# A change to a kernel

A Trainium2 kernel in raw Bass. Each change is traced through the code before it is run; then its result is given, and at the end why.

## The inputs

From the reference program:

~~~python
D_MODEL = 1024
BATCH = 1
SEQ = 256
DEPTH = 1
MIX_WIDTH = D_MODEL
MOBA_HEAD_DIM = 64
MOBA_WIDTH = MIX_WIDTH // 2
MOBA_HEADS = MOBA_WIDTH // MOBA_HEAD_DIM
MOBA_BLOCK = 256
MOBA_TOPK = 3
MOBA_Q_CHUNK = 64
GDN_HEAD_DIM = 128
GDN_WIDTH = MIX_WIDTH - MOBA_WIDTH
GDN_HEADS = GDN_WIDTH // GDN_HEAD_DIM
GDN_CONV = 4
GDN_CHUNK = 64
N_GROUPS = 4
EXPERTS_PER_GROUP = 8
EXPERT_TOPK = 2
EXPERT_FF = D_MODEL // 4
RMS_EPS = 1e-6
IN_SPLITS = (MOBA_WIDTH, MOBA_WIDTH, MOBA_WIDTH, 3 * GDN_WIDTH, GDN_WIDTH, GDN_HEADS, GDN_HEADS)
IN_PROJ_WIDTH = 3 * MOBA_WIDTH + 4 * GDN_WIDTH + 2 * GDN_HEADS
GRID_W = 64
CTX_LEN = 256
HEAD_DIM = 64
A_HEADS = 8
A_KV_HEADS = 2
A_WINDOW = 128
A_BLOCK = 128
B_HEADS = 8
NA_MAX_KH = 8
NA_KW = 16
NA_ROW_BLOCK = 2
A_WIDTH = A_HEADS * HEAD_DIM
A_KV_WIDTH = A_KV_HEADS * HEAD_DIM
B_WIDTH = B_HEADS * HEAD_DIM
MIX_WIDTH_2 = A_WIDTH + B_WIDTH
IN_COLS = A_WIDTH + 2 * A_KV_WIDTH + 3 * B_WIDTH
N_MOD = 6
ROPE_BASE = 10000.0
EPS = 1e-6
def setup_inputs(seed=0):
    out = dict(first_inputs(seed))
    for name, value in second_inputs(seed + 1).items():
        if name != "x":
            out[name + "_2"] = value
    return out
def setup_inputs(seed=0):
    import zlib
    import numpy as np
    out = dict(_drawn_inputs(seed))
    spreads = {}
    factors = {'gdn_norm': 3.549,
     'final_norm': 2.919,
     'b_mod_2': 3.455,
     'norm1_g_2': 6.725,
     'qn_a_2': 8.0,
     'kn_a_2': 8.0,
     'sink_a_2': 8.0,
     'qn_b_2': 8.0,
     'kn_b_2': 8.0,
     'rpb_b_2': 25.646,
     'on_a_2': 13.955,
     'on_b_2': 19.901,
     'norm2_g_2': 3.933}
    for name, (base, spread) in spreads.items():
        noise = np.random.default_rng([zlib.crc32(name.encode()), seed]).standard_normal(out[name].shape)
        drawn = base * np.exp(spread * noise) if base else spread * noise
        out[name] = __import__('jax').numpy.asarray(drawn.astype(out[name].dtype))
    for name, factor in factors.items():
        out[name] = (out[name] * factor).astype(out[name].dtype)
    return out
~~~

## The kernel

This version passes the check below. Parts that the changes do not touch are left out, as marked.

~~~python
from contextlib import ExitStack
import concourse.bass as bass
import numpy as np
from concourse import mybir
F32 = mybir.dt.float32
F32R = mybir.dt.float32r
I32 = mybir.dt.int32
ALU = mybir.AluOpType
ACT = mybir.ActivationFunctionType
AX = mybir.AxisListType.X
P = 128
T = 256
NB = T // P
# ... lines 14 to 20 left out
GH, GD = 4, 128
# ... lines 22 to 31 left out
AH, BH, HD = 8, 8, 64
# ... lines 33 to 46 left out
def constants():
# ... lines 48 to 83 left out
    put("columns", np.where(ok, 0.0, -BIG).reshape(NB, P, T).transpose(1, 0, 2).reshape(P, NB * T))
# ... lines 85 to 102 left out
def two_blocks(nc, consts, where, i, out):
    with ExitStack() as ctx:
        def sb(name, shape, dt=F32):
            return ctx.enter_context(nc.sbuf_tensor(name, shape, dt))
        def sem(name):
            return ctx.enter_context(nc.semaphore(name))
        C = sb("consts", [P, consts.shape[1]])
        def c(name):
            a, n = where[name]
            return C[:, a:a + n]
# ... lines 113 to 159 left out
        Wc = ar(0, NB * GH, HB)
        BTm = ar(17956, 2, NB * GH, HB)
        qk, v_nat, z = ar(4096, 8, T), ar(6144, NB, 512), ar(7168, NB, 512)
        g = ar(8192, GQKV, T)
        convin = ar(11264, GQKV, T + 3)
        bv, DU, PT = ar(11264, NB, GH, P), ar(12288, NB, GH, P), ar(13312, NB, GH, P)
        sq = ar(14372, 8, T)
        Xc, Yc, Y = ar(14372, NB * GH, HB), ar(14884, NB * GH, HB), ar(15396, NB, GH, P)
        BTc, BTx = ar(16420, NB * GH, HB), ar(16932, NB * GH, HB)
        kdec, S1, R = ar(17444, GH, P), ar(17956, GH, P), ar(18468, GH, P)
        o = ar(18980, NB, GH, P)
        mS, mE, mP = ar(20004, 2, 384), ar(20772, 2, 384), ar(21540, 2, 384)
        mixT = ar(22308, 8, T)
        mp = ar(24356, 2, 512)
        rows = ar(25636, P)
        padr = ar(25764, 1024)
        gbc = ar(26788, 2, D)
        xslot = ar(0, 4, SLOT)
        h2, xT = ar(8192, NB, D), ar(20004, KD, T)
        XT = ar(12288, KD, P)
        sg, hid, hidT, CT = ar(13312, FF), ar(13568, FF), ar(13824, FF), ar(14080, NB * P)
        Pd, PdC = ar(14336, NB, EPG, SLOTS), ar(14592, NB, EPG, SLOTS)
        Ysb = ar(14848, 2, 512)
        posall, comball = ar(15872, NB, ROUNDS * NE), ar(16384, NB, ROUNDS * NE)
        ffn_bc, fin_bc = ar(16896, D), ar(17920, D)
        rt = ar(18944, 1024)
        sqc, sqx = ar(8192, NB, D), ar(22180, NB, D)
        hnc, hTc = ar(12288, NB, D), ar(22176, KD, T)
        cA = ar(24224, NB, 256)
        cB = ar(20004, NB, 1024)
        cw, cw_ka = ar(16896, KD, CTX_W), ar(10240, KD, 256)
        first_places = {4: (xjunk[:].rearrange("p a b -> p (a b)"), ar(24480, 1024)), 5: (ar(14848, 1024), ar(15872, 1024)), 6: (ar(20004, 1024), ar(21028, 1024)),
                        7: (ar(13312, 1024), ar(25636, 1024))}
        hTx = ar(0, KD, T)
        E2, PT2 = ar(24740, 4, 512), ar(22052, 4, 512)
        sqo, sqs = ar(4096, 2, 4, P), ar(5120, 4, P)
        oT, h3T = ar(2048, KD, T), ar(0, KD, T)
        hnx = ar(4096, NB, D)
        xgain = ar(24736, NB, D)
        pA = ar(8192, NB, 768)
        pB = ar(9728, NB, 1536)
        keys_a, qaT, keys_b, qbT = ar(15360, 1, 2 * T), ar(15872, 4, T), ar(16896, 4, 2 * T), ar(18944, 4, T)
        kaT, kcaT, kbT, kcbT = keys_a[:, :, 0:T], keys_a[:, :, T:2 * T], keys_b[:, :, 0:T], keys_b[:, :, T:2 * T]
        o_scaled, share_cols, share_rows = ar(5632, 512), ar(12800, AH, HD), ar(13312, 512)
        bias = (ar(6144, BH, T), ar(0, BH, T))
        sq_kca, sq_kcb, sq_rows = ar(16384, NB, 128), ar(15360, NB, 512), ar(14336, NB, 512)
        t0, t1 = ar(12800, 512), ar(13312, 512)
        fhid, fsg = ar(6144, 2, 512), ar(7168, 2, 512)
        tabs = ar(13824, 4, NB, HD)
        grows = ar(17444, NB, 512)
        PSV = [ctx.enter_context(nc.psum_tensor(f"psv{n}", [P, 512], F32)) for n in range(3)]
        PSA = [ctx.enter_context(nc.psum_tensor(f"psa{n}", [P, 512], F32)) for n in range(3)]
        PSX = [ctx.enter_context(nc.psum_tensor(f"psx{n}", [P, 512], F32)) for n in range(2)]
        rpb_pad = nc.dram_tensor("rpb_pad", (BH, 1024), F32, kind="Internal").ap()
        out_sum_ready, out_sum_added = sem("out_sum_ready"), sem("out_sum_added")
        tokens_gained = sem("tokens_gained")
        route_gained, logits_ready = map(sem, ("route_gained", "logits_ready"))
        halves_scaled, parts_squared = sem("halves_scaled"), sem("parts_squared")
        s_ident, s_const, s_gain, s_gate, s_rows, s_small, s_wr = map(sem, ("s_ident", "s_const", "s_gain", "s_gate", "s_rows", "s_small", "s_wr"))
        s_x = [sem(f"s_x{b}") for b in range(NB)]
        s_ctx, s_fin_bc, s_ffn_bc, s_out = map(sem, ("s_ctx", "s_fin_bc", "s_ffn_bc", "s_out"))
        s_pad0, s_pad1, s_pad2, s_bias_rows, bias_done = map(sem, ("s_pad0", "s_pad1", "s_pad2", "s_bias_rows", "bias_done"))
        v_ready, v_free, a_ready, a_free = map(sem, ("v_ready", "v_free", "a_ready", "a_free"))
        mod_ready, mod_copied = sem("mod_ready"), sem("mod_copied")
        power_req, power_done, dve_chain, act_chain = map(sem, ("power_req", "power_done", "dve_chain", "act_chain"))
        moe_unit_used, moe_onehots_picked = sem("moe_unit_used"), sem("moe_onehots_picked")
        ctx_landed, ctx_ready, ctx_copied = map(sem, ("ctx_landed", "ctx_ready", "ctx_copied"))
        ctx_a_landed, ctx_a_ready, ctx_a_copied = map(sem, ("ctx_a_landed", "ctx_a_ready", "ctx_a_copied"))
        unit_landed = [sem(f"unit_landed{n}") for n in range(NS)]
        expert_landed = [sem(f"expert_landed{n}") for n in range(MU)]
        first_landed = {n: sem(f"first_landed{n}") for n in first_places}
        squares_done, rows_normed, pad_done, silu_done, conv_done, qk_squares_done, qk_normed = map(
            sem, ("squares_done", "rows_normed", "pad_done", "silu_done", "conv_done", "qk_squares_done", "qk_normed"))
        log_decay_done, decay_rows_done, decay_exp_done, decay_arg_done, decay_done, csil_ready, csil_done, softplus_req, softplus_done = map(
            sem, ("log_decay_done", "decay_rows_done", "decay_exp_done", "decay_arg_done", "decay_done", "csil_ready", "csil_done", "softplus_req",
                  "softplus_done"))
        corner_zeroed, s_swapped = sem("corner_zeroed"), sem("s_swapped")
        level_masked, moba_values_done, moba_values_copied = map(sem, ("level_masked", "moba_values_done", "moba_values_copied"))
        moba_max_done, moba_exp_done, moba_probs_done, delta_out_done, first_block_done = map(
            sem, ("moba_max_done", "moba_exp_done", "moba_probs_done", "delta_out_done", "first_block_done"))
        route_exp_req, route_exp_done, chosen_done, trips_ready = map(
            sem, ("route_exp_req", "route_exp_done", "chosen_done", "trips_ready"))
        moe_onehots_done, moe_tokens_ready, moe_tokens_copied, moe_scatter_ready, moe_scatter_copied, moe_gate_up_done, moe_silu_done, moe_hidden_done, moe_hidden_turned, moe_hidden_copied, moe_down_done, moe_down_copied, moe_sums_ready, moe_sums_added = map(
            sem, ("moe_onehots_done", "moe_tokens_ready", "moe_tokens_copied", "moe_scatter_ready", "moe_scatter_copied", "moe_gate_up_done", "moe_silu_done", "moe_hidden_done", "moe_hidden_turned", "moe_hidden_copied", "moe_down_done",
                  "moe_down_copied", "moe_sums_ready", "moe_sums_added"))
        scores2_done, exps2_done, turned2_done, probs2_copied, heads_squared = map(sem, ("scores2_done", "exps2_done", "turned2_done", "probs2_copied", "heads_squared"))
        upper_done, lower_done, columns_split = map(sem, ("upper_done", "lower_done", "columns_split"))
        gates_projected, gates_copied = sem("gates_projected"), sem("gates_copied")
        in1_upper_done, in1_lower_done = sem("in1_upper_done"), sem("in1_lower_done")
        in2_upper_done, in2_lower_done, in2_unit_used, tokens_upper_done, tokens_split = map(
            sem, ("in2_upper_done", "in2_lower_done", "in2_unit_used", "tokens_upper_done", "tokens_split"))
        last_gate_summed, last_gate_added = sem("last_gate_summed"), sem("last_gate_added")
        rows2_squared, rows2_summed, heads_turned, heads_copied = map(
            sem, ("rows2_squared", "rows2_summed", "heads_turned", "heads_copied"))
        qk2_normed, max2_done, sink_exp_done, values2_done, values2_copied = map(
            sem, ("qk2_normed", "max2_done", "sink_exp_done", "values2_done", "values2_copied"))
        sinks_shifted, shares_ready, heads_scaled, heads_summed = map(
            sem, ("sinks_shifted", "shares_ready", "heads_scaled", "heads_summed"))
        sums2_ready, halves_ready, halves_added = map(sem, ("sums2_ready", "halves_ready", "halves_added"))
        mlp_gate_summed, mlp_up_summed = sem("mlp_gate_summed"), sem("mlp_up_summed")
        mlp_bank_ready, mlp_down_done, mlp_gate_done, mlp_hidden_done, mlp_sum_done, result_done = map(
            sem, ("mlp_bank_ready", "mlp_down_done", "mlp_gate_done", "mlp_hidden_done", "mlp_sum_done", "result_done"))
        ss = col[:, 0:2]
        rstd = col[:, 4:6]
        both_ss, both_rstd = col[:, 0:4], col[:, 4:8]
        gab = col[:, 8:24].rearrange("p (b n) -> p b n", b=NB)
        beta = col[:, 24:32].rearrange("p (b n) -> p b n", b=NB)
        gl = col[:, 32:40].rearrange("p (b n) -> p b n", b=NB)
        Gc = col[:, 40:48].rearrange("p (b n) -> p b n", b=NB)
        gam = col[:, 48:56].rearrange("p (b n) -> p b n", b=NB)
        bgam = col[:, 56:60]
        nbeta = col[:, 60:68].rearrange("p (b n) -> p b n", b=NB)
        kd_arg, kd = col[:, 68:72], col[:, 72:76]
        gt = col[:, 76:100].rearrange("p (n b k) -> p n b k", n=3, b=NB)
        alog = col[:, 100:104]
        mmax = col[:, 104:108]
        msum = col[:, 108:112]
        minv = col[:, 112:116]
        ssg = col[:, 116:124]
        rsg = col[:, 132:140]
        nm2 = col[:, 144:176]
        rs2 = col[:, 176:208]
        den = col[:, 208:240]
# ... lines 283 to 413 left out
        def _(pe):
# ... lines 415 to 952 left out
            def turn_heads(name, src_of, heads):
                nonlocal nt
                pe.wait_ge(qk2_normed, NORMED[name])
                for cp in range(0, len(heads), 2):
# ... lines 957 to 959 left out
                    for m, cc in enumerate(heads[cp:cp + 2]):
# ... lines 961 to 979 left out
            def scores2(p):
                steps = []
                for n in (2 * p, 2 * p + 1):
# ... lines 983 to 985 left out
                    if kind == 1 and h == 0:
                        pe.wait_ge(bias_done, b + 1)
# ... lines 988 to 991 left out
                    else:
                        r0 = HD * (h % 2)
                        st = [(bank[:], qbT[r0:r0 + HD, h // 2, b * P:(b + 1) * P], keys_b[r0:r0 + HD, h // 2, :], True, False)]
                        for m in range(2):
                            i0, o0 = GRID * (m ^ n % 2), GRID * m
                            st.append((bank[o0:o0 + GRID, 0:T], c("flip")[i0:i0 + GRID, i0:i0 + GRID],
                                       bias[b][i0:i0 + GRID, h, :], False, True))
# ... lines 999 to 1163 left out
        def _(sp):
# ... lines 1165 to 1173 left out
            for name, src in (("attn", v("attn_norm").rearrange("l (c p) -> (l c) p", p=P)),
# ... lines 1175 to 1185 left out
                if src.shape[1] == HD:
                    sp.dma_start(rows[r0:r0 + 1, :].rearrange("a (t d) -> a t d", t=2),
                                 src.unsqueeze(1).broadcast_to((1, 2, HD))).then_inc(s_rows, 16)
# ... lines 1189 to 1196 left out
            sp.dma_start(head4[:, 0, :], v("A_log").broadcast_to((P, 4))).then_inc(s_small, 16)
            sp.dma_start(head4[:, 1, :], v("dt_bias").broadcast_to((P, 4))).then_inc(s_small, 16)
            for n, name in enumerate(("qn_a_2", "kn_a_2", "qn_b_2", "kn_b_2")):
                sp.dma_start(qkn[:, n, :], v(name).broadcast_to((P, HD))).then_inc(s_small, 16)
            sp.dma_start(sink[:], v("sink_a_2").broadcast_to((P, AH))).then_inc(s_small, 16)
            for which in range(2):
                c0 = (2 + 3 * which) * D
                sp.dma_start(gbc[:, which, :], v("b_mod_2")[:, c0:c0 + D].broadcast_to((P, D))).then_inc(s_gate, 16)
# ... lines 1205 to 1212 left out
            load_expert_unit(sp, 10, 0)
            stream(NPRE - 4, NPRE)
            sp.wait_ge(delta_out_done, 1)
            load_expert_unit(sp, 8, 0)
            load_expert_unit(sp, 11, 0)
            sp.dma_start(cw_ka, w_in2[:, 512:768].rearrange("(k p) n -> p k n", p=P)).then_inc(ctx_a_landed, 16)
            def ctx_columns(c0):
                return w_in2[:, bass.ds(c0, CTX_W)].rearrange("(k p) n -> p k n", p=P)
            def ring_place_free(n):
                sp.wait_ge(*freed[NPRE - NS + n])
            for n in range(4):
                ring_place_free(n)
                load_expert_unit(sp, n, 0)
            sp.wait_ge(v_ready, at["delta"])
            sp.wait_ge(delta_out_done, 1)
            load_first_place(sp, 5)
            sp.wait_ge(v_ready, at["mod", MOD_LAST - 1])
            sp.wait_ge(s_pad2, 16)
            load_first_place(sp, 4)
            for n in first_places:
                ring_place_free(n)
                load_expert_unit(sp, n, EPG)
            sp.wait_ge(logits_ready, 1)
            load_first_place(sp, 6)
            sp.wait_ge(a_ready, at["context turned"])
            load_first_place(sp, 7)
            def expert_slot_free(n, t):
                if n in (KD + 1, KD + 3):
                    sp.wait_ge(moe_down_done, 2 * t - 1 if n == KD + 1 else 2 * t)
                elif 4 <= n < KD:
                    sp.wait_ge(moe_gate_up_done, t)
                else:
                    sp.wait_ge(moe_unit_used, 3 * t + ({KD: -1, KD + 2: 0}[n] if n >= KD else -2))
            for n in range(MU):
                if n == EPG:
                    sp.dma_start(cw, ctx_columns(CTX_C0 + CTX_W)).then_inc(ctx_landed, 16)
                if n not in first_places:
                    expert_slot_free(n, 1)
                    load_expert_unit(sp, n, EPG)
            sp.wait_ge(trips_ready, 1)
            trips = value_trips(sp)
            first_expert, first_column = sp.alloc_register("first_expert"), sp.alloc_register("first_column")
            with sp.Fori(2, trips) as t:
                sp.reg_mov(first_expert, (t & (PASSES - 1)) * EPG)
                e0 = sp.snap(first_expert, min_val=0, max_val=NE - EPG)
                sp.reg_mov(first_column, (t & (PASSES - 1)) * CTX_W + CTX_C0)
                c0 = sp.snap(first_column, min_val=CTX_C0, max_val=CTX_C0 + (PASSES - 1) * CTX_W)
                for n in range(MU):
                    expert_slot_free(n, t)
                    load_expert_unit(sp, n, e0)
                    if n == EPG:
                        sp.dma_start(cw, ctx_columns(c0)).then_inc(ctx_landed, 16)
            sp.wait_ge(moe_gate_up_done, trips)
            sp.dma_start(cw, ctx_columns(CTX_C0)).then_inc(ctx_landed, 16)
            def bias_rows(b):
                for r2 in range(2):
                    for odd in range(2):
                        src = bass.AP(tensor=rpb_pad.tensor, offset=(7 - 2 * b - r2) * GRID + 1024 * odd,
                                      ap=[[1, GRID], [2048, BH // 2], [1, T]])
                        p0 = GRID * (r2 ^ odd)
                        heads = bias[b][p0:p0 + GRID].rearrange("p (m v) t -> p v m t", v=2)[:, odd]
                        sp.dma_start(heads, src).then_inc(s_bias_rows, 16)
            for n, (ncols, src) in enumerate(post):
                if n - NS >= len(freed2):
                    return
                if n >= NS:
                    sp.wait_ge(*freed2[n - NS])
                sp.dma_start(slot_view(NPRE + n, ncols, src), src).then_inc(unit_landed[(NPRE + n) % NS], 16)
                if n == NS - 1:
                    sp.wait_ge(moe_sums_added, 4 * trips)
                    bias_rows(0)
                if n == NS:
                    sp.wait_ge(tokens_split, NB)
                    bias_rows(1)
            for m in range(2 * NB):
                b, half = divmod(m, 2)
                sp.wait_ge(result_done, m + 1)
                sp.dma_start(out[0, b * P:(b + 1) * P, half * 512:half * 512 + 512],
                             xres[:, b, half * 512:half * 512 + 512]).then_inc(s_out, 16)
            sp.wait_ge(s_out, 16 * 2 * NB)
        @block.scalar
        def _(act):
            na = 0
            nch = 0
            def link(ins):
                nonlocal nch
                nch += 1
                ins.then_inc(act_chain, 1)
                act.wait_ge(act_chain, nch)
            def a_take():
                nonlocal na
                na += 1
                act.wait_ge(a_ready, na)
                return PSA[(na - 1) % 3]
            v = lambda name: i[name]
            act.dma_start(C[:, 0:FIRST], i["consts"][:, 0:FIRST]).then_inc(s_ident, 16)
            def squares(src, dst):
                for b in range(NB):
                    act.activation(dst[:, b, :], src[:, b, :], ACT.Square, accum_out=ss[:, b:b + 1]).then_inc(squares_done, 1)
            def turned(dst, scale=None, shift=None, pairs=(1, 3)):
                for kp in pairs:
                    bank = a_take()
                    for kk in range(2):
                        k = 2 * kp + kk
                        b_ = bank[:, kk * T:(kk + 1) * T]
                        if scale is None:
                            ins = act.activation(dst[:, k, :], b_, ACT.Copy)
                        elif shift is None:
                            ins = act.activation(dst[:, k, :], b_, ACT.Copy, scale=scale[:, k:k + 1])
                        else:
                            ins = act.activation(dst[:, k, :], b_, ACT.Identity, scale=scale[:, k:k + 1],
                                                 bias=shift[:, k:k + 1])
                    ins.then_inc(a_free, 1)
            for b in range(NB):
                act.wait_ge(s_x[b], 16)
                act.activation(hn[:, b, :], xres[:, b, :], ACT.Square, accum_out=ss[:, b:b + 1]).then_inc(squares_done, 1)
            act.wait_ge(v_free, 1)
            turned(hT, vc[:, ROWS["attn"]:ROWS["attn"] + KD])
            act.wait_ge(a_free, na)
            act.wait_ge(v_free, 3)
            act.activation(row_parts[:, 0], hT, ACT.Copy).then_inc(in1_upper_done, 1)
            def upper1(j):
                n = IN1[j]
# ... lines 1336 to 1381 left out
            for n in range(4):
                bank = a_take()
                act.activation(sq[:, 2 * n:2 * n + 2, :], bank[:].rearrange("p (c t) -> p c t", c=2), ACT.Sqrt,
                               scale=(float(GD) if n < 2 else 1.0),
                               bias=(c("epsq") if n < 2 else c("epsk"))).then_inc(a_free, 1)
            act.wait_ge(softplus_req, 1)
            link(act.activation(gt[:, 1, :, :], gt[:, 1, :, :], ACT.Exp, scale=-1.0))
            act.activation(gt[:, 1, :, :], gt[:, 1, :, :], ACT.Ln, bias=c("ones")[:, 0:1])
# ... lines 1390 to 1443 left out
            def moba_exp(h):
# ... lines 1445 to 1447 left out
                for b in range(NB):
                    s0, n = b * P, (b + 1) * P
                    ins = act.activation(mE[:, h % 2, s0:s0 + n], mS[:, h % 2, s0:s0 + n], ACT.Exp,
                                         bias=mmax[:, 2 * (h % 2) + b:2 * (h % 2) + b + 1],
# ... lines 1452 to 1468 left out
            act.dma_start(ffn_bc, v("ffn_norm").broadcast_to((P, D))).then_inc(s_ffn_bc, 16)
# ... lines 1470 to 1478 left out
            act.dma_start(fin_bc, v("final_norm").unsqueeze(0).broadcast_to((P, D))).then_inc(s_fin_bc, 16)
# ... lines 1480 to 1492 left out
            act.wait_ge(s_pad2, 16)
# ... lines 1494 to 1546 left out
            def turned_block(dst, b, scale, shift=None):
                bank = a_take()
                for kk in range(4):
# ... lines 1550 to 1553 left out
                    else:
                        ins = act.activation(d_, b_, ACT.Identity, scale=scale[:, k:k + 1], bias=shift[:, k:k + 1])
# ... lines 1556 to 1634 left out
            def exps2(n):
# ... lines 1636 to 1639 left out
                act.activation(E2[:, n % 4, :], SB[n % 4][:], ACT.Exp, bias=nm2[:, stat(n):stat(n) + 1],
# ... lines 1641 to 1692 left out
        def _(dve):
# ... lines 1694 to 1736 left out
            def heads(v, n=GH):
                return v.rearrange("p (h j) -> p h j", h=n)
            def spread(v, n):
                return v.unsqueeze(2).broadcast_to((P, v.shape[1], n))
# ... lines 1741 to 1783 left out
            dtb = head4[:, 1, :].unsqueeze(1).broadcast_to((P, NB, 4))
# ... lines 1785 to 1788 left out
            vec.tensor_tensor(wr[:], wr[:], vc[:, ROWS["ffn"]:ROWS["ffn"] + KD].unsqueeze(2).broadcast_to((P, KD, NR)),
# ... lines 1790 to 1801 left out
            vec.scalar_tensor_tensor(gl[:], gt[:, 0], -1.0, alog.unsqueeze(1).broadcast_to((P, NB, 4)),
# ... lines 1803 to 1821 left out
            def mod_cols(n):
# ... lines 1823 to 1828 left out
                else:
                    vec.tensor_tensor(modT[:, 4 * n:4 * n + 4, :], bank[:, 0:8].rearrange("p (k r) -> p k r", k=4),
                                      bcol[:, 4 * n:4 * n + 4].unsqueeze(2).broadcast_to((P, 4, 2)),
                                      ALU.add).then_inc(v_free, 1)
            for b in range(NB):
                bank = v_take()
                if b == 0:
                    dve.wait_ge(log_decay_done, 2)
                    last = heads(bank[:])[:, :, P - 1]
# ... lines 1838 to 1846 left out
            for b in range(NB):
                bank = v_take()
                vec.tensor_tensor(bv[:, b], heads(bank[:]), spread(beta[:, b, :], P), ALU.mult).then_inc(v_free, 1)
            bank = v_take()
            dve.wait_ge(decay_exp_done, 2)
            vec.tensor_tensor(kdec[:], heads(bank[:]), spread(kd, P), ALU.mult).then_inc(v_free, 1)
            dve.wait_ge(decay_done, 1)
            for b in range(NB):
                bank = v_take()
                for dst, r0, c0 in ((BTc, 0, 0), (BTc, HB, HB), (BTx, 0, HB)):
                    ins = vec.tensor_tensor(dst[r0:r0 + HB, b * GH:(b + 1) * GH, :], heads(bank[:])[r0:r0 + HB, :, c0:c0 + HB],
# ... lines 1858 to 1860 left out
                vec.tensor_tensor(PT[:, b], heads(bank[:]), DU[:, b], ALU.mult).then_inc(v_free, 1)
            def level_w(n):
                outs = [v_take()[:, 0:4 * HB].rearrange("p (k j) -> p k j", k=4) for _ in range(2)]
                scale = nbeta.rearrange("p b n -> p (b n)")
                if n == LEVELS - 1:
                    for odd in range(2):
                        def every_second(v):
                            return v.rearrange("p (k two) -> p two k", two=2)[:, odd]
                        by = every_second(scale)[HB:P].unsqueeze(2).broadcast_to((HB, 4, HB))
# ... lines 1870 to 1920 left out
            vec.tensor_copy(u[:, 0], heads(bank[:])).then_inc(v_free, 1)
            bank = v_take()
            vec.tensor_copy(S1[:], heads(bank[:])).then_inc(v_free, 1)
            bank = v_take()
            vec.tensor_copy(o[:, 0], heads(bank[:])).then_inc(v_free, 1)
# ... lines 1926 to 1932 left out
            vec.tensor_tensor(o[:, 1], heads(bank[:]), spread(gam[:, 1, :], P), ALU.mult).then_inc(v_free, 1)
            bank = v_take()
            vec.tensor_copy(u[:, 1], heads(bank[:])).then_inc(v_free, 1)
# ... lines 1936 to 1938 left out
            vec.tensor_tensor(o[:, 1], o[:, 1], heads(bank[:]), ALU.add).then_inc(v_free, 1)
# ... lines 1940 to 2000 left out
            def over(v, n):
                return v.unsqueeze(2).broadcast_to((P, NB, n))
# ... lines 2003 to 2019 left out
            for b in range(NB):
                ins = vec.scalar_tensor_tensor(picked[:, b], gw[:, b].unsqueeze(2).broadcast_to((P, NG, EG)), gmw[:, b:b + 1],
# ... lines 2022 to 2039 left out
            g4 = goh.unsqueeze(3).broadcast_to((P, NB, NG, EG))
            vec.tensor_tensor(sel[:], g4, s8.unsqueeze(2).broadcast_to((P, NB, NG, EG)), ALU.mult).then_inc(chosen_done, 1)
            dve.wait_ge(power_done, ROUTE_POWER)
            for b in range(NB):
                vec.scalar_tensor_tensor(ex[:, b, 0:NG], logits[:, b, 0:NG], gm[:, b:b + 1],
                                         rstd[:, b:b + 1].broadcast_to((P, NG)), ALU.subtract, ALU.mult)
# ... lines 2046 to 2052 left out
            slots = c("slots").rearrange("p (e s) -> p e s", e=EPG).unsqueeze(1).broadcast_to((P, NB, EPG, SLOTS))
            for b in range(NB):
                ins = vec.scalar_tensor_tensor(Pd[:, b], pos[:, b, 0:EPG].unsqueeze(2).broadcast_to((P, EPG, SLOTS)), -1.0,
# ... lines 2056 to 2074 left out
            link(vec.tensor_tensor(comb[:], g4, wi.unsqueeze(2).broadcast_to((P, NB, NG, EG)), ALU.mult))
            combs = comb.rearrange("p b g e -> p b (g e)")
            mG, mHT, mSc = PSV[1], PSV[2], (PSX[1], PSV[0])
            def onehots(t, ready):
                now = posall[:, :, bass.ds(t * EPG, EPG)].unsqueeze(3).broadcast_to((P, NB, EPG, SLOTS))
                dve.wait_ge(moe_scatter_ready, ready)
                vec.tensor_tensor(Pd[:], now, slots, ALU.is_equal).then_inc(moe_onehots_picked, 1)
            def weighted(v, t):
                dve.wait_ge(moe_onehots_picked, t + 1)
                vec.tensor_tensor(PdC[:], v.unsqueeze(3).broadcast_to((P, NB, EPG, SLOTS)), Pd[:],
# ... lines 2085 to 2109 left out
            dve.wait_ge(s_pad2, 16)
# ... lines 2111 to 2128 left out
                onehots(following, t + 1)
                sums(t)
            dve.wait_ge(moe_sums_added, 4 * trips)
            def turned_block(dst, b, scale, shift=None):
                bank = v_take()
                for k in range(4):
                    d_, b_ = dst[:, k, b * P:(b + 1) * P], bank[:, k * P:(k + 1) * P]
                    if shift is None:
                        ins = vec.tensor_scalar(d_, b_, scale[:, k:k + 1], None, ALU.mult)
                    else:
                        ins = vec.tensor_scalar(d_, b_, scale[:, k:k + 1], shift[:, k:k + 1], ALU.mult, ALU.add)
                ins.then_inc(v_free, 1)
            dve.wait_ge(parts_squared, 4 * trips)
            halves = part_ss.rearrange("p (k h b) -> p k h b", k=2, h=2)
            link(vec.tensor_tensor(both_ss.rearrange("p (k b) -> p k b", k=2), halves[:, :, 0, :], halves[:, :, 1, :], ALU.add))
            link(vec.tensor_scalar(both_rstd[:, 0:2], both_ss[:, 0:2], EPS, None, ALU.add))
            vec.scalar_tensor_tensor(both_rstd[:, 2:4], both_rstd[:, 0:2], EPS, both_ss[:, 2:4],
                                     ALU.mult, ALU.add).then_inc(power_req, 1)
            nrs += 1
            dve.wait_ge(power_done, nrs)
            for b in range(NB):
                vec.tensor_scalar(hnx[:, b, :], xgain[:, b, :], both_rstd[:, 2 + b:3 + b], None, ALU.mult).then_inc(rows_normed, 1)
            for b in range(NB):
                turned_block(hTx, b, modA[:, 0, :], modT[:, 0:KD, 0])
            def lower2(n):
                dve.wait_ge(in2_upper_done, n)
                vec.tensor_tensor(ring_lower[:, (NPRE + n) % NS, :], slot_of(NPRE + n), in2_place(n)[:],
                                  ALU.subtract).then_inc(in2_lower_done, 1)
            def head_sums(name, srcs):
                nonlocal nrs
                first, nh = NORM_AT[name]
                for b, src in enumerate(srcs):
                    dve.wait_ge(rows2_squared, SQUARED[name] + b)
                    n = 2 * nh // len(srcs)
                    vec.tensor_reduce(ssn[:, first + b * n:first + (b + 1) * n], src, AX, ALU.add).then_inc(rows2_summed, 1)
                dve.wait_ge(rows2_summed, SQUARED[name] + len(srcs) - 1)
                a_, n = norm_cols(name)
                vec.tensor_scalar(rsn[:, a_:a_ + n], ssn[:, a_:a_ + n], 1.0 / HD, EPS, ALU.mult, ALU.add).then_inc(power_req, 1)
                nrs += 1
                at["power", name] = nrs
            def by_heads(v, nh):
                return v.rearrange("p (h d) -> p h d", h=nh)
            def head_scale(name, views, gain=None):
                first, nh = NORM_AT[name]
                dve.wait_ge(power_done, at["power", name])
                for b in range(NB):
                    xv = by_heads(views[b], nh)
                    ins = vec.tensor_tensor(xv, xv, spread(rsn[:, first + b * nh:first + (b + 1) * nh], HD), ALU.mult)
                    if gain is not None:
                        link(ins)
                        tt, ta = by_heads(t0[:, 0:nh * HD], nh), by_heads(t1[:, 0:nh * HD], nh)
                        vec.tensor_tensor(tt, xv, tabs[:, 2 * gain, b, :].unsqueeze(1).broadcast_to((P, nh, HD)), ALU.mult)
                        for u_ in range(2):
                            for w_ in range(2):
                                a_, o_ = 32 * u_ + 16 * w_, 32 * u_ + 16 * (1 - w_)
                                sn = tabs[:, 2 * gain + 1, b, a_:a_ + 16].unsqueeze(1).broadcast_to((P, nh, 16))
                                ins = vec.tensor_tensor(ta[:, :, a_:a_ + 16], xv[:, :, o_:o_ + 16], sn, ALU.mult)
                        link(ins)
                        ins = vec.tensor_tensor(xv, tt, ta, ALU.add)
# ... lines 2188 to 2193 stand in the diff
                                  ALU.subtract).then_inc(tokens_split, 1)
            lower2(1)
            columns_out(PSX[1], 0, trips)
            lower2(2)
            lower2(3)
            head_sums("kca", [sq_kca.rearrange("p b (h d) -> p (b h) d", h=2)])
            head_sums("kcb", [sq_kcb.rearrange("p b (h d) -> p (b h) d", h=8)])
            for b in range(NB):
                vec.tensor_scalar(xres[:, b, :], xgain[:, b, :], both_rstd[:, b:b + 1], None,
                                  ALU.mult).then_inc(first_block_done, 1)
            dve.wait_ge(first_block_done, NB)
            head_sums("ka", [sq_rows.rearrange("p b (h d) -> p b h d", d=HD)[:, :, 0:2, :]])
            lower2(4)
            dve.wait_ge(v_free, nv)
            dve.wait_ge(in2_unit_used, 1)
            vec.tensor_scalar(qnb_col, vc[:, ROWS["qnb"]:ROWS["qnb"] + 1], 0.125, None, ALU.mult)
            for n in range(2):
                gain, by = qkn[:, n, :], (0.125, 1.0)[n]
                vec.scalar_tensor_tensor(tabs[:, 2 * n], c("cos").rearrange("p (b d) -> p b d", b=NB), by,
                                         gain.unsqueeze(1).broadcast_to((P, NB, HD)), ALU.mult, ALU.mult)
                for w_ in range(2):
                    def part(v_, w__):
                        return v_.rearrange("p (u w s) -> p u w s", u=2, w=2)[:, :, w__, :]
                    for b in range(NB):
                        ins = vec.scalar_tensor_tensor(part(tabs[:, 2 * n + 1, b, :], w_),
                                                       part(c("sin")[:, b * HD:(b + 1) * HD], w_), by,
                                                       part(gain, 1 - w_), ALU.mult, ALU.mult)
            link(ins)
            head_scale("kca", [cA[:, b, 0:128] for b in range(NB)])
            head_scale("kcb", [cB[:, b, 0:512] for b in range(NB)])
            lower2(5)
# ... lines 2225 to 2230 stand in the diff
            head_sums("kb", [by_heads(sq_rows[:, b, :], 8) for b in range(NB)])
            lower2(8)
# ... lines 2233 to 2238 stand in the diff
                vec.tensor_tensor(gv, gv, PSX[1][:], ALU.add).then_inc(last_gate_added, 1)
            def shift_sinks(k):
                dve.wait_ge(max2_done, 8 * k + 8)
                vec.tensor_tensor(den[:, stats_of(k)], sink[:], nm2[:, stats_of(k)], ALU.add).then_inc(sinks_shifted, 1)
            def shares(k):
                dve.wait_ge(exps2_done, 8 * k + 8)
                total = rs2[:, stats_of(k)]
                if k % 2 == 0:
                    dve.wait_ge(sink_exp_done, k // 2 + 1)
                    link(vec.tensor_tensor(total, total, den[:, stats_of(k)], ALU.add))
                link(vec.reciprocal(total, total))
                if k >= 1:
                    dve.wait_ge(turned2_done, shares_at(k - 1) + 1)
                vec.tensor_copy(share_cols, total.unsqueeze(2).broadcast_to((P, AH, HD))).then_inc(shares_ready, 1)
            def outputs(k):
                b, kind = divmod(k, 2)
                dve.wait_ge(values2_done, 8 * k + 8)
                dve.wait_ge(probs2_copied, shares_at(k) + 1)
                vec.tensor_tensor(o_scaled, PSX[k % 2][:], share_rows, ALU.mult).then_inc(heads_scaled, 1)
                dve.wait_ge(heads_scaled, k + 1)
                for cc in range(4):
                    row = ROWS["on_a"] + 4 * kind + cc
                    ins = vec.tensor_scalar(oT[:, 4 * kind + cc, b * P:(b + 1) * P], o_scaled[:, cc * P:(cc + 1) * P],
                                            vc[:, row:row + 1], None, ALU.mult)
                ins.then_inc(values2_copied, 1)
            def head_sums2(k):
                dve.wait_ge(heads_squared, k + 1)
                vec.tensor_reduce(sqs[:, k, :], sqo[:, k % 2, :, :].rearrange("p c t -> p t c"), AX,
                                  ALU.add).then_inc(heads_summed, 1)
            def head_norm(b):
                nonlocal nrs
                dve.wait_ge(sums2_ready, 3 + b)
                nrs += 1
                assert nrs == HEAD_POWERS[b]
                vec.tensor_scalar(rs5[:, 2 * b:2 * b + 2], PSX[0][:, 4 * b:4 * b + 4].rearrange("p (k c) -> p k c", c=2)[:, :, 0],
                                  1.0 / 512, EPS, ALU.mult, ALU.add).then_inc(power_req, 1)
            def lower(q):
                dve.wait_ge(upper_done, q + 1)
                kind, n = mlp[q]
                hi, lo = (unit_parts[q % 3][:, m, :] for m in range(2))
                vec.tensor_tensor(lo, slot_of(NPRE + at["mlp"] + 3 * n + kind), hi, ALU.subtract).then_inc(lower_done, 1)
            def max2(p):
                for n in (2 * p, 2 * p + 1):
                    b, kind, h = tiles2[n]
                    dve.wait_ge(scores2_done, n + 1)
                    bank, j = at["SB"][n % 4], stat(n)
                    if kind == 0:
                        far = bank[:, (1 - b) * P:(2 - b) * P]
                        link(vec.tensor_tensor(far, far, c("window")[:, b * P:(b + 1) * P], ALU.add))
                        link(vec.tensor_reduce(mxt[:, n % 2:n % 2 + 1], bank[:], AX, ALU.max))
                        vec.tensor_scalar(nm2[:, j:j + 1], mxt[:, n % 2:n % 2 + 1], sink[:, h:h + 1], -1.0,
                                          ALU.max, ALU.mult).then_inc(max2_done, 1)
                    else:
                        vec.tensor_reduce(nm2[:, j:j + 1], bank[:], AX, ALU.max, negate=True).then_inc(max2_done, 1)
            for p in range(NT // 2 + 4):
                if p < NT // 2:
                    max2(p)
                    if p % 8 == 3:
                        shift_sinks(p // 4)
# ... lines 2298 to 2358 left out
                for fc in range(2):
                    dve.wait_ge(mlp_bank_ready, 4 * n + 3 + fc)
                    summed(fhid[:, n % 2, fc * T:(fc + 1) * T], GU[fc][1]).then_inc(mlp_up_summed, 1)
                dve.wait_ge(mlp_up_summed, 2 * n + 2)
                dve.wait_ge(mlp_gate_done, 2 * n + 2)
                if n >= 2:
                    dve.wait_ge(mlp_down_done, n - 1)
                link(vec.tensor_tensor(fhid[:, n % 2, :], fsg[:, n % 2, :], fhid[:, n % 2, :], ALU.mult))
                hi, lo = hid_parts[:, n % 2, 0, :], hid_parts[:, n % 2, 1, :]
                link(vec.tensor_copy(hi, fhid[:, n % 2, :]))
                vec.tensor_tensor(lo, fhid[:, n % 2, :], hi, ALU.subtract).then_inc(mlp_hidden_done, 1)
                for q in behind[1:]:
                    lower(q)
            acc = (PSX[0], PSX[1], at["ffn"][0][0], at["ffn"][1][0])
            for m in range(2 * NB):
                b, half = divmod(m, 2)
                tm = (t0, t1)[m % 2]
                dve.wait_ge(mlp_sum_done, m + 1)
                if m >= 2:
                    dve.wait_ge(result_done, m - 1)
                xv = xres[:, b, half * 512:half * 512 + 512]
                link(vec.tensor_tensor(tm, acc[m][:], gbc[:, 1, half * 512:half * 512 + 512], ALU.mult))
                vec.tensor_tensor(xv, xv, tm, ALU.add).then_inc(result_done, 1)
        @block.gpsimd
        def _(pool):
            nrs = 0
            pl = nc.gpsimd
            def power(dst):
                nonlocal nrs
                nrs += 1
                pool.wait_ge(power_req, nrs)
                pl.tensor_tensor(dst, dst, c("neghalf")[:, 0:dst.shape[1]], ALU.pow).then_inc(power_done, 1)
            pl.memset(csil[:], 0.0).then_inc(csil_ready, 1)
            pl.memset(convin[:, :, 0:TAPS - 1], 0.0).then_inc(pad_done, 1)
            pl.memset(padr[0:BH, :], 0.0).then_inc(s_pad0, 1)
            pool.wait_ge(s_ident, 16)
            power(rstd)
            pool.wait_ge(s_pad0, 1)
            pool.dma_start(padr[0:BH, 48:48 + 15 * 64].rearrange("h (r c) -> h r c", c=64)[:, :, 0:31],
                           i["rpb_b_2"].rearrange("l h r c -> (l h) r c")).then_inc(s_pad1, 16)
            pool.wait_ge(s_pad1, 16)
            pool.dma_start(rpb_pad, padr[0:BH, :]).then_inc(s_pad2, 16)
            pool.wait_ge(s_const, 16)
            for n in range(LEVELS - 1):
                if n == 0:
                    pool.wait_ge(v_free, at["BT"])
                if n >= 2:
                    pool.wait_ge(v_ready, at["W", n - 2])
                pl.tensor_tensor(BTm[:, n % 2], BTc[:], c(f"level{n}").unsqueeze(1).broadcast_to((P, NB * GH, HB)),
                                 ALU.mult).then_inc(level_masked, 1)
            pool.wait_ge(level_masked, LEVELS - 1)
            pl.memset(Y[HB:P].rearrange("p b h j -> p (b h) j")[:, :, 0:HB], 0.0).then_inc(corner_zeroed, 1)
            pool.wait_ge(corner_zeroed, 1)
            power(rsg)
            power(rs5[:, 0:2])
            power(rstd)
            power(both_rstd)
            for name in ("kca", "kcb", "ka", "qa", "kb", "qb"):
# ... lines 2417 to 2426 stand in the diff
_INS = ['x', 'attn_norm', 'w_in', 'conv_w', 'A_log', 'dt_bias', 'gdn_norm', 'w_out', 'ffn_norm', 'w_group',
        'w_router', 'w_gate', 'w_up', 'w_down', 'final_norm', 'c_2', 'ctx_2', 'c_ctx_2', 'w_mod_2', 'b_mod_2',
        'norm1_g_2', 'w_in_2', 'qn_a_2', 'kn_a_2', 'sink_a_2', 'qn_b_2', 'kn_b_2', 'rpb_b_2', 'on_a_2', 'on_b_2',
        'w_out_2', 'norm2_g_2', 'w_gate_2', 'w_up_2', 'w_down_2']
def kernel(**inputs):
    import concourse.bacc as _bacc
    from concourse.bass_utils import run_bass_kernel_spmd as _run
    nc = _bacc.Bacc("TRN2", target_bir_lowering=False, num_devices=1)
    consts, where = constants()
    arrays, aps = {}, {}
    for name in _INS + ["consts"]:
        a = consts if name == "consts" else np.ascontiguousarray(inputs[name])
        arrays[f"in_{name}_dram"] = a
        aps[name] = nc.dram_tensor(f"in_{name}_dram", a.shape, mybir.dt.from_np(a.dtype), kind="ExternalInput").ap()
    out = nc.dram_tensor("out_dram", (1, T, D), F32, kind="ExternalOutput").ap()
    two_blocks(nc, consts, where, aps, out)
    r = _run(nc, [arrays], core_ids=[0])
    return r.results[0]["out_dram"]
~~~

## The check

Each version is built for the chip and then run in the instruction-level simulator with its race detector on. The run must end, and the outputs must be finite and agree with the reference within bounds. A version can fail by a data race, a semaphore race, a deadlock, NaN or inf, wrong values, a read of memory that it has not written, or a refusal by the build. The simulator fills memory that was never written with NaN and refuses most reads of bytes that still belong to an earlier tile. The race detector takes semaphore waits and drains, with what follows from them, as order. Queue order serves between TensorE's matmuls and transposes, except in the row-tile case below; on another engine it does not order a compute instruction's write after an earlier compute instruction's read, whatever the distance. It also counts as data races, when nothing orders them, two engines on one PSUM bank and 32-partition quadrant, reads included; two matmuls from different row tiles of one tiling mode into one bank and quadrant; and two Pool instructions in which different Q7 cores both read or both write the same 16 partitions, the cores being counted from each operand's start partition. A wait on an engine's compute instruction covers its earlier compute instructions. Most reads of SBUF or PSUM bytes last written under another tensor's name are refused, padding included.

## Change 1, to the kernel above

~~~diff
--- before.py
+++ after.py
@@ -2188,6 +2188,10 @@
                         if b == 0:
                             link(ins)
                 ins.then_inc(qk2_normed, 1)
+            def mask_bias(b):
+                mask = c("columns")[:, b * T:(b + 1) * T].unsqueeze(1).broadcast_to((P, BH, T))
+                dve.wait_ge(s_bias_rows, 64 * (b + 1))
+                vec.tensor_tensor(bias[b], bias[b], mask, ALU.add).then_inc(bias_done, 1)
             for b in range(NB):
                 dve.wait_ge(tokens_upper_done, b + 1)
                 vec.tensor_tensor(token_parts[:, 1, b], hTx[:, :, b * P:(b + 1) * P], token_parts[:, 0, b],
@@ -2225,6 +2229,7 @@
             head_scale("ka", [pA[:, b, 512:640] for b in range(NB)], 1)
             lower2(6)
             head_sums("qa", [by_heads(sq_rows[:, b, :], 8) for b in range(NB)])
+            mask_bias(0)
             lower2(7)
             dve.wait_ge(qk2_normed, NORMED["ka"])
             head_scale("qa", [pA[:, b, 0:512] for b in range(NB)], 0)
@@ -2233,6 +2238,7 @@
             head_scale("kb", [pB[:, b, 512:1024] for b in range(NB)])
             head_sums("qb", [by_heads(sq_rows[:, b, :], 8) for b in range(NB)])
             head_scale("qb", [pB[:, b, 0:512] for b in range(NB)])
+            mask_bias(1)
             def last_gate():
                 dve.wait_ge(last_gate_summed, 1)
                 gv = gbc[:, 1, 512:1024]
@@ -2417,10 +2423,6 @@
                 first, n = norm_cols(name)
                 power(rsn[:, first:first + n])
             for b in range(NB):
-                mask = c("columns")[:, b * T:(b + 1) * T].unsqueeze(1).broadcast_to((P, BH, T))
-                pool.wait_ge(s_bias_rows, 64 * (b + 1))
-                pl.tensor_tensor(bias[b], bias[b], mask, ALU.add).then_inc(bias_done, 1)
-            for b in range(NB):
                 power(rs5[:, 2 * b:2 * b + 2])
             for b in range(NB):
                 power(rstd[:, b:b + 1])
~~~

### Trace

1. The diff, hunk by hunk.
- Hunk 1 defines `mask_bias(b)` on VectorE: it waits on `s_bias_rows`, adds `c("columns")` into `bias[b]` in place, and increments `bias_done`.
- Hunk 2 calls `mask_bias(0)` between `head_sums("qa", ...)` and `lower2(7)`.
- Hunk 3 calls `mask_bias(1)` after `head_scale("qb", ...)`.
- Hunk 4 removes the same add from Pool, with the waits `pool.wait_ge(s_bias_rows, 64)` and `128`.

2. Operands. `bias = (ar(6144, BH, T), ar(0, BH, T))`, shape [128, 8, 256], elements 6144..8191 and 0..2047. The mask is [128, 256] broadcast to [128, 8, 256]. Both inputs are SBUF and start at partition 0, which is legal for `tensor_tensor`. `C` is loaded long before and VectorE already reads `c("cos")`.

3. Increments of `s_bias_rows`. `bias_rows(b)` issues 2 × 2 DMAs of 16 each, so 64 per call and 128 in total. SP issues them here:
- `if n == NS - 1: sp.wait_ge(moe_sums_added, 4 * trips); bias_rows(0)`
- `if n >= NS: sp.wait_ge(*freed2[n - NS])`, then `if n == NS: sp.wait_ge(tokens_split, NB); bias_rows(1)`

SP has no wait on `s_bias_rows` between the two calls. All eight DMAs share one semaphore.

4. Can the wait for 64 be met by increments from `bias_rows(1)`? The Trainium skill, DMA: Bandwidth & Descriptors, states that with two DMAs in flight on one semaphore a later one's completions can fill the count, and that completion is not FIFO per issuing engine. The wait for 64 is sound if `bias_rows(1)` is ordered after it, or after the completion of the first four DMAs.

5. What gates `bias_rows(1)`. `tokens_split` comes from VectorE before `lower2(1)`, well before `mask_bias(0)`. The contents of `freed2[0]` are left out. It frees the ring place of post unit 0, and VectorE's `in2_unit_used >= 1` wait shows that unit 0 is used early, before `lower2(5)`. Nothing printed places the issue of `bias_rows(1)` after the new wait.

6. The old position of the same wait. Pool waited for 64 after `power(rsn...)` for "qb", which follows VectorE's `head_sums("qb")`, after `lower2(8)`. That wait is also later than the issue of `bias_rows(1)`, so something must have ordered completions before it. At that point `lower2(8)` had waited `in2_upper_done >= 8`, which depends on the landing of post unit 8.

7. Which units landed before each position. The units are issued on SP in this order: unit NS-1, `bias_rows(0)`, unit NS, `bias_rows(1)`, unit NS+1. The loops `for n in range(4): ring_place_free(n)` and `first_places` 4..7 index `freed[NPRE - NS + n]`, which points to NS = 8; the definition is left out. With that value unit 7 precedes `bias_rows(0)` and unit 8 lies between the two calls. Neither the old nor the new position has a landed unit issued after `bias_rows(1)`. The new wait follows `lower2(6)` only.

8. What this does to the wait values. In the old code one engine waited 64, ran its add, and waited 128, with `bias_rows(1)` possibly in flight at the 64 wait. The printed lines give no order there either, and the same holds for the new wait. The old place did lie behind unit 8's landing, a full-size DMA issued after the first four bias DMAs on the same queue. The new place lies behind units up to 6, all issued before `bias_rows(0)`. So `mask_bias(0)` waits for 64 with nothing showing that the first four DMAs finished, while `bias_rows(1)` may be issued already. Mixed increments can meet the count, and the add would read `bias[0]` partly unlanded.

9. Deadlock. `bias_rows(0)` needs `moe_sums_added >= 4 * trips`, which VectorE passed earlier. `bias_rows(1)` needs `freed2[0]` and `tokens_split`, both ahead of `mask_bias(1)`. Neither new wait closes a cycle.

10. `bias_done`. One engine increments it twice in order, 1 then 2, matching `pe.wait_ge(bias_done, b + 1)`.

11. Removed Pool waits. The following `power(rs5...)` waits on `power_req` itself and does not touch `bias`.

12. Neighbours. `head_sums("qa")` reads `sq_rows` (14336..15359), and `head_scale("qb")` writes `pB` (9728..12799). Both are disjoint from `bias`. Earlier users of those bytes (`hTx` at 0..2047) are ordered by `freed2[0]` and `tokens_split` through SP's DMA and `s_bias_rows`.

13. Weighing. The one open point is `dve.wait_ge(s_bias_rows, 64)`, now placed ahead of any landing issued after `bias_rows(0)`, while `bias_rows(1)` increments the same semaphore unordered. The values of NS and `freed2` are not printed, so a pass remains plausible. The forecast is a semaphore race on `s_bias_rows`.

Verdict before the run: it fails with a semaphore race (chance of passing: 42 in 100).

### Result

The version failed with a semaphore race.

~~~text
SemaphoreRace: DVE (I-6476) waits for semaphore $123 s_bias_rows >= 64, which can be met by SP (I-4626) (incremented it to 16), SP (I-4627) (incremented it to 32), SP (I-4628) (incremented it to 48), SP (I-4629) (incremented it to 64) and also by SP (I-4633) (incremented it to 80), SP (I-4634) (incremented it to 96), SP (I-4635) (incremented it to 112), SP (I-4636) (incremented it to 128): on hardware the wait may pass after either.
~~~

## Trying a fix

Step 8 found it: DVE's wait in `mask_bias(0)` for `s_bias_rows` at 64 should count SP's increments to 16 through 64 from `bias_rows(0)`, but the unordered ones to 80 through 128 from `bias_rows(1)` can fill it.

~~~diff
--- before.py
+++ after.py
@@ -1284,4 +1284,5 @@
                 if n == NS:
                     sp.wait_ge(tokens_split, NB)
+                    sp.wait_ge(s_bias_rows, 64)
                     bias_rows(1)
             for m in range(2 * NB):
~~~

SP now issues `bias_rows(1)` only after all four DMAs of `bias_rows(0)` have landed, so the four later increments are ordered after those that the wait for 64 counts. The wait for 128 needs all eight. SP waits only for transfers already issued, so no cycle is added. The remaining risk is a data race hidden so far, where Pool's former place in the order protected a left-out access; `bias_done` still orders the printed readers in `scores2`. Chance of passing: 91 in 100.

The patched version passed the check.

The run confirms that holding `bias_rows(1)` until `s_bias_rows` reaches 64 cures the race; the patched version was not run on a chip. Both mask adds stay on VectorE. Given up is the overlap of the first four bias transfers with `bias_rows(1)` and with what SP issues behind it. The forecast's left-out access was a guess, and the run reported no fault there.

## Why change 1 failed

For a wait for at least a count, a further increment is safe when it is ordered after the wait, or after the increments that the wait counts. The Trainium skill, DMA: Bandwidth & Descriptors, says why this matters: with DMAs in flight on one semaphore, a later one's completions can fill the count. A chip could be harmed too: the add could read `bias[0]` before its rows land (not run).

The shared semaphore also stood in the kernel that passed. There the wait sat on Pool behind `power` for "qb", hence behind `lower2(8)`. That late position likely protected it, through lines that are left out.

The trace in hindsight. Steps 4 and 8 decided the forecast. Step 6 says, with no printed line to show it, that the old wait came after the issue of `bias_rows(1)`. Step 5 rested on the left-out `freed2`; the message settles that the later increments are not ordered safely for the new wait. Step 7 guessed NS = 8, which stays unprinted. Step 8 suggested that unit 8's landing protected the old Pool wait; that rested on the same guess and on left-out lines, and no run shows it. The DMA skill page says completion is not FIFO per issuing engine, so on a chip a later landing covers only the engines it used. Step 4 also named the order that the patched version supplies: `bias_rows(1)` after the completion of the first four DMAs. The trace named no second fault, and the run of the patched version reported none.

To carry over. When a wait for a partial count of a DMA semaphore is added or moved, list every DMA that increments that semaphore and check that those beyond the count are issued only after the wait or after the counted ones have landed, or that something ahead of the wait shows that the counted ones have landed. If neither holds, let the issuing engine wait for the partial count before it issues the rest, or give each destination buffer its own semaphore.
